# A change to a kernel

A Trainium2 kernel in Tile for eight cores. Each change is traced through the code before it is run; then its result is given, and at the end why.

## The inputs

From the reference program:

~~~python
D_MODEL = 1024
BATCH = 1
SEQ = 512
DEPTH = 2
GRID_W = 64
CTX_LEN = 256
RET_HEADS = 4
RET_DIM = 64
RET_W = RET_HEADS * RET_DIM
RET_CHUNK = 128
MLA_HEADS = 8
MLA_NOPE = 64
MLA_ROPE = 32
MLA_V = 64
MLA_Q_RANK = 256
MLA_KV_RANK = 128
MLA_W = MLA_HEADS * MLA_V
POOL_GROUPS = 4
POOL_WINDOWS = (2, 4, 8, 16)
POOL_W = D_MODEL - RET_W - MLA_W
POOL_GDIM = POOL_W // POOL_GROUPS
MIX_W = RET_W + MLA_W + POOL_W
IN_SIZES = (RET_W, RET_W, RET_W, RET_W, MLA_Q_RANK, MLA_KV_RANK, MLA_ROPE, POOL_W)
IN_W = sum(IN_SIZES)
D_FF = 4 * D_MODEL
Q_BLOCK = 128
ROPE_BASE = 10000.0
EPS = 1e-6
kernel_name = "hybrid_retention_mla_pool_dit"
_drawn_inputs = setup_float32
def setup_float32(seed: int = 0) -> dict:
    key = jax.random.key(0)
    ks = jax.random.split(key, 20)
    f32 = jnp.float32
    def nrm(k, shape, fan_in):
        return jax.random.normal(k, shape, f32) * (fan_in ** -0.5)
    def gain(k, shape):
        return 1.0 + 0.02 * jax.random.normal(k, shape, f32)
    base = 1.0 - 2.0 ** (-5.0 - jnp.arange(RET_HEADS, dtype=f32))
    logit = jnp.log(base) - jnp.log1p(-base)
    ret_decay_logit = jnp.broadcast_to(logit, (DEPTH, 2, RET_HEADS)) + 0.1 * jax.random.normal(ks[12], (DEPTH, 2, RET_HEADS), f32)
    return {
        "x": jax.random.normal(ks[0], (BATCH, SEQ, D_MODEL), f32),
        "c": jax.random.normal(ks[1], (BATCH, D_MODEL), f32),
        "ctx": jax.random.normal(ks[2], (BATCH, CTX_LEN, D_MODEL), f32),
        "c_ctx": jax.random.normal(ks[3], (D_MODEL,), f32),
        "w_ada": nrm(ks[4], (DEPTH, D_MODEL, 6 * D_MODEL), D_MODEL),
        "b_ada": 0.01 * jax.random.normal(ks[5], (DEPTH, 6 * D_MODEL), f32),
        "norm_mix": gain(ks[6], (DEPTH, D_MODEL)),
        "w_in": nrm(ks[7], (DEPTH, D_MODEL, IN_W), D_MODEL),
        "q_norm": gain(ks[8], (DEPTH, MLA_Q_RANK)),
        "w_uq": nrm(ks[9], (DEPTH, MLA_Q_RANK, MLA_HEADS * (MLA_NOPE + MLA_ROPE)), MLA_Q_RANK),
        "kv_norm": gain(ks[10], (DEPTH, MLA_KV_RANK)),
        "w_ukv": nrm(ks[11], (DEPTH, MLA_KV_RANK, MLA_HEADS * (MLA_NOPE + MLA_V)), MLA_KV_RANK),
        "ret_decay_logit": ret_decay_logit,
        "w_pool": nrm(ks[13], (DEPTH, POOL_GROUPS, POOL_GDIM, POOL_GDIM), POOL_GDIM),
        "pool_scale": 1.0 + 0.1 * jax.random.normal(ks[14], (DEPTH, POOL_W), f32),
        "w_out": nrm(ks[15], (DEPTH, MIX_W, D_MODEL), MIX_W),
        "norm_mlp": gain(ks[16], (DEPTH, D_MODEL)),
        "w_ff1": nrm(ks[17], (DEPTH, D_MODEL, D_FF), D_MODEL),
        "w_ff2": nrm(ks[18], (DEPTH, D_FF, D_MODEL), D_FF),
        "norm_final": gain(ks[19], (D_MODEL,)),
    }
def setup_float32(seed=0):
    import zlib
    import numpy as np
    out = dict(_drawn_inputs(seed))
    spreads = {}
    factors = {'norm_mix': 4.255, 'q_norm': 8.0, 'kv_norm': 8.0, 'norm_mlp': 2.839, 'norm_final': 2.899}
    for name, (base, spread) in spreads.items():
        noise = np.random.default_rng([zlib.crc32(name.encode()), seed]).standard_normal(out[name].shape)
        drawn = base * np.exp(spread * noise) if base else spread * noise
        out[name] = __import__('jax').numpy.asarray(drawn.astype(out[name].dtype))
    for name, factor in factors.items():
        out[name] = (out[name] * factor).astype(out[name].dtype)
    return out
def setup_inputs():
    return {k: jnp.asarray(v).astype(jnp.bfloat16) for k, v in setup_float32(0).items()}
~~~

## The kernel

This version passes the check below. Parts that the changes do not touch are left out, as marked.

~~~python
from contextlib import ExitStack
import numpy as np
import concourse.bass as bass
from concourse import mybir
from concourse.masks import make_identity
BF = mybir.dt.bfloat16
F32 = mybir.dt.float32
H16 = mybir.dt.float16
A = mybir.AluOpType
AF = mybir.ActivationFunctionType
X = mybir.AxisListType.X
EPS = 1e-6
def input_shard_spec():
    ax = ("core_a", "core_b", "hbm")
    return {
        "x": (None, ax, None),
        "ctx": (None, ax, None),
        "c": (None, ax),
        "c_ctx": (ax,),
        "w_ada": (None, ax, None),
        "w_ff1": (None, None, ax),
        "w_ff2": (None, ax, None),
    }
def _f16(a):
    return np.ascontiguousarray(a).astype(np.float16)
def _angles(dim):
    n = dim // 4
    inv = 10000.0 ** (-np.arange(n, dtype=np.float64) / n)
    t = np.arange(512)
    row, col = t // 64, t % 64
    return np.concatenate([row[:, None] * inv, col[:, None] * inv], axis=-1)
def _tables():
# ... lines 33 to 46 left out
    band = np.zeros((8, 128, 1280))
    for r in range(8):
        half, g = 1 - r // 4, r % 4
        w = (2, 4, 8, 16)[g]
        for length, n, off in ((512, 256, 0), (256, 128, 1024)):
            m = np.zeros((length, n))
            for i in range(n):
                t = half * n + i
                lo, hi = max(t - w // 2, 0), min(t - w // 2 + w, length)
                m[lo:hi, i] = 1.0 / (hi - lo)
                m[t, i] -= 1.0
            nt = length // 128
            band[r, :, off:off + nt * n] = m.reshape(nt, 128, n).transpose(1, 0, 2).reshape(128, nt * n)
    fin = np.zeros((128, 368), np.float32)
    for p in range(128):
        fin[p, 112 + p % 16] = 1.0
        fin[p, 240:][np.arange(128) % 16 == p % 16] = 1.0 / 1024
    return fin, _f16(qk), _f16(q), _f16(kpe), _f16(perm), _f16(band)
def kernel(tc, ins, outs):
    nc = tc.nc
# ... lines 67 to 79 left out
    sb = es.enter_context(tc.sbuf_pool(name="sb", bufs=1))
    psa = es.enter_context(tc.psum_pool(name="psa", bufs=2))
    psb = es.enter_context(tc.psum_pool(name="psb", bufs=4))
    V, S, T, G, SP = nc.vector, nc.scalar, nc.tensor, nc.gpsimd, nc.sync
    sync_dep = mybir.DependencyInfo(mybir.DependencyClass.Sync, mybir.DependencyReason.DATA)
    pid = nc.partition_id()
    hf = pid // 4
    hd = pid % 4
    def after(i, *deps):
        for d in deps:
            tc.add_manual_dep(i.ins, d.ins.name, sync_dep, reason="pace")
        return i
    WARM = {0: 1, 3: 5, 9: 2, 15: 1, 17: 1, 51: 9, 56: 7, 92: 2, 125: 7, 129: 6}
    nps = [0]
    def fill(t):
        for _ in range(WARM.get(nps[0], 0)):
            T.matmul(t[:, 0:512], lhsT=wz[:, 0:128], rhs=wz[:], start=True, stop=True)
        nps[0] += 1
        return t
    def pA():
        return fill(psa.tile([128, 1024], F32, name=f"pA{nps[0]}_", tag="A"))
    def pB():
        return fill(psb.tile([128, 512], F32, name=f"pB{nps[0]}_", tag="B"))
    def st(shape, dt, name, l=""):
        return sb.tile(shape, dt, name=f"{name}{l}", tag=name)
    es.enter_context(tc.manual_schedule())
    rows1 = sb.tile([128, 128], BF, name="rows1")
    rows2 = sb.tile([14, 128], BF, name="rows2")
    crow = sb.tile([2, 128], BF, name="crow")
    ada = sb.tile([128, 6144], BF, name="ada")
    xt = sb.tile([96, 1024], BF, name="xt")
    wAg = sb.tile([128, 8, 256], BF, name="wAg")
    wAc = sb.tile([128, 8, 416], BF, name="wAc")
    wB = sb.tile([128, 8, 256], BF, name="wB")
    wuq = sb.tile([128, 2, 128], BF, name="wuq")
    wukv = sb.tile([128, 128], BF, name="wukv")
    wout = sb.tile([128, 8, 1024], BF, name="wout")
    w1 = sb.tile([128, 8, 512], BF, name="w1")
    w2 = sb.tile([128, 4, 1024], BF, name="w2")
    tabqk = sb.tile([128, 1024], H16, name="tabqk")
    tabq = sb.tile([128, 512], H16, name="tabq")
    tabk = sb.tile([128, 64], H16, name="tabk")
    perm = sb.tile([128, 128], H16, name="perm")
    band = sb.tile([128, 1280], H16, name="band")
    hbase = sb.tile([128, 2], F32, name="hbase")
    dec = sb.tile([1, 16], BF, name="dec")
    pscale = sb.tile([128, 2], BF, name="pscale")
    wpool = sb.tile([64, 2, 64], BF, name="wpool")
    def win(l):
        return ins["w_in"][l].rearrange("(k p) n -> p k n", p=128)
    def load_wac(l, k0, k1):
        return SP.dma_start(out=wAc[:, k0:k1], in_=win(l)[:, k0:k1, 1024:1440])
    def load_wag(l):
        return SP.dma_start(out=wAg[:], in_=win(l)[:, :, 768:1024])
    def load_wb(l, c, src):
        return SP.dma_start(out=wB[:, :, c:c + 64], in_=win(l)[:, :, bass.ds(hd * 64 + src, 64)])
    def load_small(l):
        src = ins["w_uq"][l].rearrange("(k p) n -> p k n", p=128)
        a = SP.dma_start(out=wuq[:, :, 0:96], in_=src[:, :, bass.ds(pid * 96, 96)])
        b = SP.dma_start(out=wukv[:], in_=ins["w_ukv"][l, :, bass.ds(pid * 128, 128)])
        return a, b
    def load_wout(l, i):
        src = ins["w_out"][l]
        if i < 2:
            return SP.dma_start(out=wout[0:64, 4 * i:4 * i + 4, :], in_=src[256 + 256 * i:512 + 256 * i, :].rearrange("(r p) n -> p r n", p=64))
        off = hf * 768 if i == 2 else 768 - hf * 768
        return SP.dma_start(out=wout[64:128, 4 * i - 8:4 * i - 4, :], in_=src[bass.ds(off, 256), :].rearrange("(r p) n -> p r n", p=64))
    def load_w1(l, k0, k1):
        return SP.dma_start(out=w1[:, k0:k1, :], in_=ins["w_ff1"][l].rearrange("(k p) n -> p k n", p=128)[:, k0:k1, :])
    def load_w2(l, k0, k1):
        return SP.dma_start(out=w2[:, k0:k1, :], in_=ins["w_ff2"][l].rearrange("(k p) n -> p k n", p=128)[:, k0:k1, :])
    def load_ada(l, j0, j1):
        return SP.dma_start(out=ada[:, j0 * 1024:j1 * 1024], in_=ins["w_ada"][l, :, j0 * 1024:j1 * 1024])
# ... lines 153 to 155 left out
    S.dma_start(out=xt[0:64, :], in_=ins["x"][0])
    S.dma_start(out=xt[64:96, :], in_=ins["ctx"][0])
    S.preload_act_table_set("natural_log_exp_and_others")
    SP.dma_start(out=tabqk[:], in_=d_qk[:, :])
    S.dma_start(out=dec[:], in_=ins["ret_decay_logit"][:, :, :].rearrange("l d h -> (l d h)").unsqueeze(0))
# ... lines 161 to 168 left out
    ident = sb.tile([128, 128], BF, name="ident")
    make_identity(nc, ident[:])
    eps = sb.tile([128, 1], F32, name="eps")
    V.memset(eps[:], EPS)
    wz = sb.tile([128, 512], BF, name="wz")
    V.memset(wz[:], 0.0)
    ones = {}
    for n in (1024, 256, 128, 64):
        ones[n] = sb.tile([128, 128], BF, name=f"ones{n}")
        V.memset(ones[n][:], 1.0 / n)
    one_row = sb.tile([1, 128], BF, name="one_row")
    V.memset(one_row[:], 1.0)
    mxz = sb.tile([128, 6, 97], H16, name="mxz")
    vv = sb.tile([128, 6, 128], H16, name="vv")
    hL = sb.tile([128, 8, 512], H16, name="hL")
    hC = sb.tile([128, 8, 256], H16, name="hC")
    cL = sb.tile([128, 3, 512], H16, name="cL")
    cC = sb.tile([128, 3, 256], H16, name="cC")
    kf = sb.tile([128, 768], H16, name="kf")
    mixr = [sb.tile([128, 8, t], H16, name=f"mixr{t}") for t in (96, 64)]
    LATP = ((0, 3), (3, 6), (6, 8))
    CTXP = ((0, 4), (4, 8))
    ffrL = [sb.tile([128, 8, (b - a) * 64], H16, name=f"ffrL{a}") for a, b in LATP]
    ffrC = [sb.tile([128, 8, (b - a) * 32], H16, name=f"ffrC{a}") for a, b in CTXP]
    modg = [sb.tile([128, 8, n], F32, name=f"modg{i}") for i, n in enumerate((32, 64, 96))]
    ofin = [wout[:, j, :].rearrange("p (b c) -> p b c", b=8) for j in range(4)]
    shared = [hL[:], hC[:], cL[:], cC[:], kf[64:96], wout[:]] + [t[:] for t in mixr + ffrL + ffrC + modg]
    io = sb.tile([128, 1280], H16, name="io")
    G.iota(io[:, 0:1024].rearrange("p (a b) -> p a b", a=4), [[-128, 4], [1, 256]], base=0, channel_multiplier=-1, allow_small_or_imprecise_dtypes=True)
    G.iota(io[:, 1024:1280].rearrange("p (a b) -> p a b", a=2), [[-128, 2], [1, 128]], base=0, channel_multiplier=-1, allow_small_or_imprecise_dtypes=True)
    iof = sb.tile([128, 512], H16, name="iof")
    G.iota(iof[:].rearrange("p (a b) -> p a b", a=2), [[-128, 2], [1, 256]], base=256, channel_multiplier=-1, allow_small_or_imprecise_dtypes=True)
    iob = sb.tile([128, 512], H16, name="iob")
    G.iota(iob[:].rearrange("p (a b) -> p a b", a=2), [[128, 2], [-1, 256]], base=512, channel_multiplier=1, allow_small_or_imprecise_dtypes=True)
    V.memset(kf[96:97, :], 1.0)
    G.memset(mxz[:], 0.0)
    G.memset(vv[:, :, 64:128], 1.0)
    cc = es.enter_context(tc.collective(replica_groups=[list(range(8))], shared_outs=shared, sems=48))
    sems = list(cc.sems)
    def send(dst, src, repeat=None, rearrange=None, sync=None, sizes=None):
        s = sems.pop(0)
        inc = cc.remote_dma_broadcast_einops(dst, src, remote_sem=s, repeat=repeat, rearrange=rearrange, sizes=sizes)
        trig = cc.last_trigger
        cc.wait_inc(s, inc, acquire=[dst if sync is None else sync])
        return trig
    def send_tok(dst, src):
        n = dst.shape[2]
        return send(dst.rearrange("p k (r t) -> p k r t", r=8), src, repeat="R p k t -> S p k R t", sync=dst)
    pt = psb.tile([128, 144], BF, name="ptr", tag="B")
    T.transpose(pt[:, 142:144], crow[:], ident[0:2, 0:2])
    cT = sb.tile([128, 144], F32, name="cT")
    V.tensor_copy(cT[:, 142:144], pt[:, 142:144])
    nfin = cT[:, 128:136]
    sc = sb.tile([128, 2], F32, name="sc")
    S.activation(sc[:], cT[:, 142:144], AF.Exp, scale=-1.0)
    V.tensor_scalar(sc[:], sc[:], 1.0, None, A.add)
    V.reciprocal(sc[:], sc[:])
    scb = sb.tile([128, 2], H16, name="scb")
    V.tensor_tensor(scb[:], sc[:], cT[:, 142:144], A.mult)
    modf = [sb.tile([128, 6, 8, 2], F32, name=f"modf{l}") for l in range(2)]
    ms_inst = []
    def mods_send(j0, j1, dst):
        p = pB()
        n = (j1 - j0) * 16
        for m in range(j0 * 8, j1 * 8):
            o = (m - j0 * 8) * 2
            T.matmul(p[:, o:o + 2], lhsT=ada[:, m * 128:(m + 1) * 128], rhs=scb[:], start=True, stop=True)
        ms = st([128, n], F32, f"ms{n}")
        ms_inst.append(V.tensor_copy(ms[:], p[:, 0:n]))
        return send(dst[:], ms[:], repeat="R p f -> S p R f")
    def mods_recv(l, j0, j1, dst):
        n = (j1 - j0) * 16
        mv = modf[l][:, j0:j1].rearrange("p j k g -> p (j k g)")
        V.tensor_reduce(mv, dst[:].rearrange("p r c -> p c r"), axis=X, op=A.add)
        m3 = modf[l][:, j0:j1].rearrange("p j k g -> p (j k) g")
        bb = cT[:, 48 * l + j0 * 8:48 * l + j1 * 8].unsqueeze(2).to_broadcast([128, n // 2, 2])
        V.tensor_tensor(m3, m3, bb, A.add)
    def make_gain(l, j, c0, name):
        g = sb.tile([128, 8, 2], F32, name=name)
        nb = cT[:, c0:c0 + 8].unsqueeze(2).to_broadcast([128, 8, 2])
        V.scalar_tensor_tensor(g[:], modf[l][:, j], 1.0, nb, A.add, A.mult)
        return g
    TT = (64, 32)
    C0 = (0, 64)
    x = [sb.tile([128, 8, n], F32, name=f"x{n}") for n in TT]
    xg = [sb.tile([128, 8, n], F32, name=f"xg{n}") for n in TT]
    sq = [sb.tile([128, 8, n], BF, name=f"sq{n}") for n in TT]
    h = [sb.tile([128, 8, n], H16, name=f"h{n}") for n in TT]
    def build_lg():
        pd = pB()
        T.matmul(pd[:, 0:16], lhsT=one_row[:], rhs=dec[:], start=True, stop=True)
        V.tensor_copy(dsel[:].unsqueeze(2), pd[:, 0:16].rearrange("p (a h) -> p a h", h=4)[:, :, bass.ds(hd, 1)])
        S.activation(dab[:], dsel[:], AF.Abs)
        S.activation(dab[:], dab[:], AF.Exp, scale=-1.0)
        S.activation(dab[:], dab[:], AF.Ln, bias=1.0)
    def build_lg2():
        V.scalar_tensor_tensor(lg[:], dsel[:], 0.0, dab[:], A.min, A.subtract)
        V.tensor_scalar(nlg[:], lg[:], -1.0, None, A.mult)
        V.tensor_scalar(lgb[:], lg[:], hbase[:, 0:1], None, A.mult)
        lgb1 = lgb[:].rearrange("p (l d) -> p l d", d=2)[:, :, 1]
        V.tensor_scalar(lgb1, lgb1, -1.0, None, A.mult)
    dsel = sb.tile([128, 4], F32, name="dsel")
    dab = sb.tile([128, 4], F32, name="dab")
    lg = sb.tile([128, 4], F32, name="lg")
    nlg = sb.tile([128, 4], F32, name="nlg")
    lgb = sb.tile([128, 4], F32, name="lgb")
    dpos = sb.tile([128, 1280], H16, name="dpos")
    def build_pos(op, dst):
        for lo, hi, c in ((0, 1024, 0), (1024, 1280, 1)):
            V.tensor_scalar(dst[:, lo:hi], io[:, lo:hi], hbase[:, c:c + 1], 0.0, A.add, op)
    D = [sb.tile([128, 1792], H16, name="D")] * 2
    E1 = sb.tile([128, 1280], H16, name="E1")
    E2 = sb.tile([128, 1280], H16, name="E2")
    E3 = sb.tile([128, 1024], H16, name="E3")
    def decay_exp_a(l):
        n = 1280 if l == 0 else 1024
        S.activation(E1[:, 0:n], dpos[:, 0:n], AF.Exp, scale=lg[:, 2 * l:2 * l + 1])
        S.activation(E2[:, 0:n], io[:, 0:n], AF.Exp, scale=nlg[:, 2 * l + 1:2 * l + 2])
    def decay_exp_b(l):
        S.activation(E3[:, 0:512], iof[:], AF.Exp, scale=lg[:, 2 * l:2 * l + 1], bias=lgb[:, 2 * l:2 * l + 1])
        S.activation(E3[:, 512:1024], iob[:], AF.Exp, scale=lg[:, 2 * l + 1:2 * l + 2], bias=lgb[:, 2 * l + 1:2 * l + 2])
    def decay_mul(l):
        e = G
        e.tensor_tensor(D[l][:, 0:1024], E1[:, 0:1024], E2[:, 0:1024], A.mult)
        if l == 0:
            e.tensor_tensor(D[l][:, 1536:1792], E1[:, 1024:1280], E2[:, 1024:1280], A.mult)
    def decay_add(l):
        G.tensor_tensor(D[l][:, 1024:1536], E3[:, 0:512], E3[:, 512:1024], A.add)
    px = psb.tile([128, 8, 96], BF, name="px", tag="B")
    for k in range(8):
        T.transpose(px[:, k, :], xt[:, k * 128:(k + 1) * 128], ident[0:96, 0:96])
    for g in range(2):
        S.copy(x[g][:], px[:, :, C0[g]:C0[g] + TT[g]])
    for g in range(2):
        S.activation(sq[g][:], x[g][:], AF.Square)
    mods_send(0, 2, modg[0])
    build_lg()
    build_pos(A.max, dpos)
    build_pos(A.min, io)
    build_lg2()
    after(load_wac(0, 4, 8), ms_inst[0])
    load_wb(0, 0, 0)
    load_wb(0, 64, 256)
    SP.dma_start(out=tabk[64:128, :], in_=d_kpe[bass.ds(pid, 1)].rearrange("o p n -> (o p) n"))
    pn = pB()
    for g in range(2):
        for k in range(8):
            T.matmul(pn[:, C0[g]:C0[g] + TT[g]], lhsT=ones[1024][:], rhs=sq[g][:, k, :], start=k == 0, stop=k == 7)
    r0 = st([128, 96], F32, "rn")
    S.activation(r0[:], pn[:, 0:96], AF.Ln, bias=eps[:])
    S.activation(r0[:], r0[:], AF.Exp, scale=-0.5)
    T.transpose(pt[:, 0:128], rows1[:], ident[:])
    T.transpose(pt[:, 128:142], rows2[:], ident[0:14, 0:14])
    S.copy(cT[:, 0:142], pt[:, 0:142])
    for g in range(2):
        c = slice(C0[g], C0[g] + TT[g])
        V.tensor_tensor(xg[g][:], x[g][:], r0[:, c].unsqueeze(1).to_broadcast([128, 8, TT[g]]), A.mult)
    def norm_sq(g, k0, k1, gain, eng=None):
        S.activation(sq[g][:, k0:k1], x[g][:, k0:k1], AF.Square)
        (eng or V).tensor_tensor(xg[g][:, k0:k1], x[g][:, k0:k1], gain[:, k0:k1, g:g + 1].to_broadcast([128, k1 - k0, TT[g]]), A.mult)
    def norm_sum(pn, g, k0, k1, off=None):
        o = C0[g] if off is None else off
        for k in range(k0, k1):
            T.matmul(pn[:, o:o + TT[g]], lhsT=ones[1024][:], rhs=sq[g][:, k, :], start=k == 0, stop=k == 7)
    def norm_rstd(pn, g, off=None):
        o = C0[g] if off is None else off
        r = st([128, TT[g]], F32, f"rn{g}")
        S.activation(r[:], pn[:, o:o + TT[g]], AF.Ln, bias=eps[:])
        S.activation(r[:], r[:], AF.Exp, scale=-0.5)
        return r
    def norm_apply(r, g, k0, k1, shift):
        shp = [128, k1 - k0, TT[g]]
        V.tensor_tensor(xg[g][:, k0:k1], xg[g][:, k0:k1], r[:].unsqueeze(1).to_broadcast(shp), A.mult)
        V.tensor_tensor(h[g][:, k0:k1], xg[g][:, k0:k1], shift[:, k0:k1, g:g + 1].to_broadcast(shp), A.add)
        dst = (hL, hC)[g]
        return send_tok(dst[:, k0:k1], h[g][:, k0:k1])
    silug = sb.tile([128, 4, 96], H16, name="silug")
    def prep_weights(l):
        wk2 = st([128, 8, 64], BF, "wk2", l)
        V.tensor_copy(wk2[:, :, 0:32], wAc[:, :, 384:416])
        V.tensor_copy(wk2[:, :, 32:48], wAc[:, :, 400:416])
        V.tensor_copy(wk2[:, :, 48:64], wAc[:, :, 384:400])
        return wk2
    def prep_uq():
        V.tensor_copy(wuq[:, :, 96:112], wuq[:, :, 80:96])
        V.tensor_copy(wuq[:, :, 112:128], wuq[:, :, 64:80])
    def prep_vm(l):
        wvm = st([128, 8], F32, "wvm", l)
        V.tensor_reduce(wvm[:], wB[:, :, 128:192], axis=X, op=A.add)
        V.tensor_scalar(wvm[:], wvm[:], 1.0 / 64.0, None, A.mult)
        return wvm
    def prep_v(l, wvm, eng, mid=None):
        wvu = st([128, 8, 128], H16, "wvu", l)
        G.tensor_copy(wvu[:, :, 64:128], wB[:, :, 192:256])
        if mid:
            mid()
        eng.tensor_tensor(wvu[:, :, 0:64], wB[:, :, 128:192], wvm[:].unsqueeze(2).to_broadcast([128, 8, 64]), A.subtract)
        return wvu
    kt_inst = []
    wd = psa.tile([128, 1024], F32, name="wd", tag="A")
    def dum(n):
        for _ in range(n):
            T.matmul(wd[:, 0:512], lhsT=wz[:, 0:128], rhs=wz[:], start=True, stop=True)
    def own_mm(l, g, wk2):
        n = TT[g]
        ms = (2,) if l == 1 and g == 1 else (2, 0, 1)
# ... lines 375 to 380 left out
        sqc = st([128, 3, n], BF, f"sqc{n}", l)
        pcv = pc[:, 0:192].rearrange("p (m t) -> p m t", t=64)[:, :, 0:n]
        m0 = min(ms)
        S.activation(sqc[:, m0:3], pcv[:, m0:3], AF.Square)
        pk = pB()
        for k in range(8):
            T.matmul(pk[0:64, 0:n], lhsT=wk2[:, k, :], rhs=h[g][:, k, :], start=k == 0, stop=k == 7)
        return n, ms, m0, sqc, pcv, pk
    def own_stage(l, g, wk2):
        return own_red(l, g, own_mm(l, g, wk2))
    def own_red(l, g, parts):
        n, ms, m0, sqc, pcv, pk = parts
        p2 = pB()
        T.matmul(p2[:, 64:64 + n], lhsT=ones[128][:], rhs=sqc[:, 2], start=True, stop=True)
# ... lines 395 to 402 left out
        else:
            V.tensor_copy(kpx[64:96, :], pk[0:32, 0:n])
        rc = st([128, 2, n], F32, f"rc{n}", l)
        q0 = 0 if m0 == 0 else 1
        S.activation(rc[:, q0:2], p2[:, 0:128].rearrange("p (m t) -> p m t", t=64)[:, q0:2, 0:n], AF.Ln, bias=eps[:])
        S.activation(rc[:, q0:2], rc[:, q0:2], AF.Exp, scale=-0.5)
        cn = st([128, 3, n], H16, f"cn{n}", l)
        for m in ms:
            gcol = 136 + 2 * l + m if m < 2 else 140 + l
            V.scalar_tensor_tensor(cn[:, m], pcv[:, m], cT[:, gcol:gcol + 1], rc[:, m // 2], A.mult, A.mult)
        dst = (cL, cC)[g]
        send_tok(dst[:, m0:3], cn[:, m0:3])
        kd = kf[64:96, 0:512] if g == 0 else kf[64:96, 512:768]
        return send(kd.rearrange("p (r t) -> p r t", r=8), kpx[64:96, :], repeat="R p f -> S p R f", sync=kd)
    def gate_stage(l):
        pg = pB()
        for i in range(2):
            for g in range(2 - l):
                for k in range(8):
                    T.matmul(pg[:, i * 128 + C0[g]:i * 128 + C0[g] + TT[g]], lhsT=wAg[:, k, i * 128:i * 128 + 128], rhs=h[g][:, k, :], start=k == 0, stop=k == 7)
        Tq = 96 if l == 0 else 64
        pgv = pg[:, 0:256].rearrange("p (i t) -> p i t", t=128)[:, :, 0:Tq]
        sg_ = st([128, 2, 96], F32, "sg", l)
        sg = sg_[:, :, 0:Tq]
        S.activation(sg, pgv, AF.Exp, scale=-1.0)
        S.activation(sg, sg, AF.Ln, bias=1.0)
        S.activation(sg, sg, AF.Exp, scale=-1.0)
        sv = silug[64:128, :, 0:Tq].rearrange("p (i e) t -> p e i t", e=2)
        for e in range(2):
            V.tensor_tensor(sv[:, e], pgv[e * 64:e * 64 + 64], sg[e * 64:e * 64 + 64], A.mult)
    qscale = 96.0 ** -0.5
    class Mix:
        pass
    def qk_lat(M, parts=((0, 8),), mid=None):
        l = M.l
        qk = pB()
        for i, (k0, k1) in enumerate(parts):
            if i:
                mid()
            for k in range(k0, k1):
                T.matmul(qk[:], lhsT=wB[:, k, 0:128], rhs=hL[:, k, :], start=k == 0, stop=k == 7)
        M.qks = st([128, 512], H16, "qks", l)
        S.copy(M.qks[:], qk[:])
        M.qh = st([64, 384], H16, "qh", l)
        M.kh = st([64, 768], H16, "kh", l)
    def qk_rope(M):
        pp = pB()
        T.matmul(pp[:], lhsT=perm[:], rhs=M.qks[:], start=True, stop=True)
        rt1 = st([128, 512], H16, "rt1", M.l)
        rt2 = st([128, 512], H16, "rt2", M.l)
        V.tensor_tensor(rt1[:], M.qks[:], tabqk[:, 0:512], A.mult)
        V.tensor_tensor(rt2[:], pp[:], tabqk[:, 512:1024], A.mult)
        V.tensor_tensor(M.qh[:, 0:256], rt1[0:64, bass.ds(hf * 256, 256)], rt2[0:64, bass.ds(hf * 256, 256)], A.add)
        V.tensor_tensor(M.kh[:, 0:512], rt1[64:128, :], rt2[64:128, :], A.add)
    def qk_ctx(M):
        qk = pB()
        for k in range(8):
            T.matmul(qk[:, 0:256], lhsT=wB[:, k, 0:128], rhs=hC[:, k, :], start=k == 0, stop=k == 7)
        S.copy(M.kh[:, 512:768], qk[64:128, 0:256])
        if M.l == 0:
            S.mul(M.qh[:, 256:384], qk[0:64, bass.ds(hf * 128, 128)], 0.125)
    def v_proj(M, t0, t1):
        vu = pB()
        for t in range(t0, t1):
            for k in range(8):
                lt = hL[:, k, t * 128:t * 128 + 128] if t < 4 else hC[:, k, t * 128 - 512:t * 128 - 384]
                T.matmul(vu[:, (t - t0) * 128:(t - t0) * 128 + 128], lhsT=lt, rhs=M.wvu[:, k, :], start=k == 0, stop=k == 7)
        S.copy(M.vus[:, t0:t1], vu[:, 0:(t1 - t0) * 128].rearrange("p (a b) -> p a b", b=128))
    def mla_lat(M):
        l = M.l
        qa = pB()
        for m in range(2):
            T.matmul(qa[:], lhsT=wuq[:, m, :], rhs=cL[:, m, :], start=m == 0, stop=m == 1)
        kn = pB()
        T.matmul(kn[0:64, :], lhsT=wukv[:, 0:64], rhs=cL[:, 2, :], start=True, stop=True)
        pv = pB()
        for t in range(4):
            T.matmul(pv[:, t * 64:t * 64 + 64], lhsT=cL[:, 2, t * 128:t * 128 + 128], rhs=wukv[:, 64:128], start=True, stop=True)
        M.qf = st([128, 768], H16, "qf", l)
        qt = st([128, 512], F32, "qt", l)
        S.mul(M.qf[0:64, 0:512], qa[0:64, :], qscale)
        V.tensor_tensor(qt[64:128, :], qa[64:128, :], tabq[64:128, :], A.mult)
        V.tensor_tensor(M.qf[64:96, 0:512], qt[64:96, :], qt[96:128, :], A.add)
        S.copy(kf[0:64, 0:512], kn[0:64, :])
        S.copy(vv[:, 0:4, 0:64], pv[:, 0:256].rearrange("p (a b) -> p a b", b=64))
    def mla_ctx(M):
        kn = pB()
        T.matmul(kn[0:64, 0:256], lhsT=wukv[:, 0:64], rhs=cC[:, 2, :], start=True, stop=True)
        S.copy(kf[0:64, 512:768], kn[0:64, 0:256])
        if M.l == 0:
            qa = pB()
            for m in range(2):
                T.matmul(qa[:, 0:256], lhsT=wuq[:, m, :], rhs=cC[:, m, :], start=m == 0, stop=m == 1)
            S.mul(M.qf[0:96, 512:768], qa[0:96, 0:256], qscale)
        pv = pB()
        for t in range(2):
            T.matmul(pv[:, t * 64:t * 64 + 64], lhsT=cC[:, 2, t * 128:t * 128 + 128], rhs=wukv[:, 64:128], start=True, stop=True)
        S.copy(vv[:, 4:6, 0:64], pv[:, 0:128].rearrange("p (a b) -> p a b", b=64))
    def pool_stage(M):
        l = M.l
        n = 384 if l == 0 else 256
        pp = pB()
        for t in range(4):
            T.matmul(pp[0:64, 0:256], lhsT=M.vus[:, t, 64:128], rhs=band[:, t * 256:t * 256 + 256], start=t == 0, stop=t == 3)
        if l == 0:
            for t in range(2):
                T.matmul(pp[0:64, 256:384], lhsT=M.vus[:, 4 + t, 64:128], rhs=band[:, 1024 + t * 128:1152 + t * 128], start=t == 0, stop=t == 1)
        pls = st([64, 384], H16, "pls", l)
        S.copy(pls[:, 0:n], pp[0:64, 0:n])
        M.pls = pls
    def pool_out(M):
        l = M.l
        n = 384 if l == 0 else 256
        py = pB()
        if l == 0:
            V.tensor_copy(pscf[64:128, :], pscale[64:128, :])
        T.matmul(py[64:128, 0:n], lhsT=wpool[:, l, :], rhs=M.pls[:, 0:n], start=True, stop=True)
        V.tensor_scalar(M.mix[64:128, bass.ds(4 - hf * 4, 4), 0:64], py[64:128, 0:256].rearrange("p (r t) -> p r t", t=64), pscf[64:128, l:l + 1], None, A.mult)
        if l == 0:
            V.tensor_scalar(M.mix[64:128, bass.ds(4 - hf * 4, 4), 64:96], py[64:128, 256:384].rearrange("p (r t) -> p r t", t=32), pscf[64:128, l:l + 1], None, A.mult)
    def scores(M, t):
        s = pA()
        lq = M.qf[0:96, t * 128:t * 128 + 128]
        if t < 4:
            T.matmul(s[:, 0:512], lhsT=lq, rhs=kf[0:96, 0:512], start=True, stop=True)
            T.matmul(s[:, 512:768], lhsT=lq, rhs=kf[0:96, 512:768], start=True, stop=True)
        else:
            T.matmul(s[:, 0:256], lhsT=lq, rhs=kf[0:96, 512:768], start=True, stop=True)
        n = 768 if t < 4 else 256
        V.tensor_reduce(mxz[:, t, 96:97], s[:, 0:n], axis=X, op=A.max)
    def max_row(M, i):
        p = pB()
        for u in range(2):
            T.matmul(p[0:97, u * 128:u * 128 + 128], lhsT=mxz[:, 2 * i + u, :], rhs=ident[:], start=True, stop=True)
        S.mul(M.qf[96:97, i * 256:i * 256 + 256], p[96:97, 0:256], -1.0)
    def probs(M, i, jp):
        p = pB()
        for u in range(2):
            j = 2 * jp + u
            T.matmul(p[:, u * 256:u * 256 + 256], lhsT=kf[0:97, j * 128:j * 128 + 128], rhs=M.qf[0:97, i * 256:i * 256 + 256], start=True, stop=True)
        pv = p[:].rearrange("p (u q) -> p u q", u=2)
        if i < 2:
            S.activation(M.PT[i][:, 2 * jp:2 * jp + 2, :], pv, AF.Exp)
        else:
            S.activation(M.PTc[:], pv, AF.Exp)
    def pv_mm(M, i):
        po = M.pos[i] = (pA() if i < 2 else pB())[:, 0:256]
        if i < 2:
            for t in range(6):
                T.matmul(po, lhsT=vv[:, t, :], rhs=M.PT[i][:, t, :], start=t == 0, stop=t == 5)
        else:
            for t in range(2):
                T.matmul(po, lhsT=vv[:, 4 + t, :], rhs=M.PTc[:, t, :], start=t == 0, stop=t == 1)
    def pv_out(M, i):
        po = M.pos[i]
        rl = M.rl[i][64:128, :]
        V.reciprocal(rl, po[64:128])
        if i < 2:
            dst, n = M.mix[0:64, 4 * i:4 * i + 4, 0:64], 64
        else:
            dst, n = M.mix[0:64, :, 64:96], 32
        V.tensor_tensor(dst, po[0:64].rearrange("p (r t) -> p r t", t=n), rl.rearrange("p (r t) -> p r t", t=n), A.mult)
    def ret_scores(M, i):
        s = pB()
        if i < 3:
            for u in range(2):
                t = 2 * i + u
                T.matmul(s[:, u * 256:u * 256 + 256], lhsT=M.kh[:, t * 128:t * 128 + 128], rhs=M.qh[:, 0:256], start=True, stop=True)
            V.tensor_tensor(M.SA[:, i * 512:i * 512 + 512], s[:], D[M.l][:, i * 512:i * 512 + 512], A.mult)
        else:
            for u in range(2):
                T.matmul(s[:, u * 128:u * 128 + 128], lhsT=M.kh[:, 512 + u * 128:640 + u * 128], rhs=M.qh[:, 256:384], start=True, stop=True)
            V.tensor_tensor(M.SA[:, 1536:1792], s[:, 0:256], D[M.l][:, 1536:1792], A.mult)
    def ret_pv(M):
        L0 = M.l == 0
        M.pr = pr = pB()
        for t in range(6):
            T.matmul(pr[64:128, 0:256], lhsT=M.vus[:, t, 0:64], rhs=M.SA[:, t * 256:t * 256 + 256], start=t == 0, stop=t == 5)
        if L0:
            for t in range(2):
                T.matmul(pr[64:128, 256:384], lhsT=M.vus[:, 4 + t, 0:64], rhs=M.SA[:, 1536 + t * 128:1664 + t * 128], start=t == 0, stop=t == 1)
        n = 384 if L0 else 256
        M.sqr = st([128, 384], BF, "sqr", M.l)
        S.activation(M.sqr[64:128, 0:n], pr[64:128, 0:n], AF.Square)
    def ret_out(M):
        L0 = M.l == 0
        n = 384 if L0 else 256
        pw = pB()
        T.matmul(pw[64:128, 0:n], lhsT=ones[64][64:128, 0:64], rhs=M.sqr[64:128, 0:n], start=True, stop=True)
        rr = st([128, 384], F32, "rr", M.l)
        S.activation(rr[64:128, 0:n], pw[64:128, 0:n], AF.Ln, bias=eps[64:128])
        S.activation(rr[64:128, 0:n], rr[64:128, 0:n], AF.Exp, scale=-0.5)
        mix, pr = M.mix, M.pr
        V.tensor_tensor(mix[64:128, bass.ds(hf * 4, 4), 0:64], pr[64:128, 0:256].rearrange("p (r t) -> p r t", t=64), rr[64:128, 0:256].rearrange("p (r t) -> p r t", t=64), A.mult)
        if L0:
            V.tensor_tensor(mix[64:128, bass.ds(hf * 4, 4), 64:96], pr[64:128, 256:384].rearrange("p (r t) -> p r t", t=32), rr[64:128, 256:384].rearrange("p (r t) -> p r t", t=32), A.mult)
    def new_mix(l):
        M = Mix()
        M.l = l
        M.pos = {}
        M.mix = st([128, 8, 96 if l == 0 else 64], H16, f"mix{l}")
        M.vus = st([128, 6, 128], H16, "vus", l)
        M.PT = [st([128, 6, 256], H16, f"PT{i}", l) for i in range(2)]
        M.PTc = st([128, 2, 256], H16, "PTc", l) if l == 0 else None
        M.SA = st([128, 1792], H16, "SA", l)
        M.rl = [st([128, 256], F32, f"rl{i}", l) for i in range(3 - l)]
        return M
    def attend0(M, mods_a, mods_b):
# ... lines 611 to 629 left out
            probs(M, 1, jp)
        max_row(M, 2)
        ret_pv(M)
        pv_mm(M, 0)
        probs(M, 2, 2)
        pv_out(M, 0)
        pool_stage(M)
        ret_out(M)
        pv_mm(M, 1)
        pv_out(M, 1)
        pv_mm(M, 2)
        pool_out(M)
        mods_a()
        pv_out(M, 2)
        trig = send(mixr[0][:], M.mix[:], rearrange="R p S f -> S p R f")
        return trig, mods_b()
    def attend1(M):
# ... lines 647 to 661 left out
        pool_stage(M)
        pv_mm(M, 0)
        ret_pv(M)
        pv_out(M, 0)
        pool_out(M)
        pv_mm(M, 1)
        ret_out(M)
        pv_out(M, 1)
        return send(mixr[1][:], M.mix[:], rearrange="R p S f -> S p R f")
    def out_proj(l, gain2):
        L0 = l == 0
        Tq = 96 if L0 else 64
        gs = (0, 1) if L0 else (0,)
        mr = mixr[l]
        V.tensor_tensor(mr[64:128, bass.ds(hf * 4, 4), :], mr[64:128, bass.ds(hf * 4, 4), :], silug[64:128, :, 0:Tq], A.mult)
        pn = pA()
        def tail(mp):
            for g in gs:
                norm_sq(g, 2 * mp, 2 * mp + 2, gain2, G if mp < 3 else V)
                norm_sum(pn, g, 2 * mp, 2 * mp + 2, off=512 * g)
# ... lines 682 to 701 left out
    def relu2(act, m, c, p):
        S.activation(act[:, m, c], p, AF.Relu, scale=1.0 / 16.0)
        V.tensor_tensor(act[:, m, c], act[:, m, c], act[:, m, c], A.mult)
    def w1_piece(act, m, g):
        p = pB()
        n, src, c = (512, hL, slice(0, 512)) if g == 0 else (256, hC, slice(512, 768))
        for k in range(8):
            T.matmul(p[:, 0:n], lhsT=w1[:, k, m * 128:m * 128 + 128], rhs=src[:, k, :], start=k == 0, stop=k == 7)
        relu2(act, m, c, p[:, 0:n])
    def w1_lat(act):
        pa = pA()
        for k in range(8):
            for m in range(2):
                T.matmul(pa[:, m * 512:m * 512 + 512], lhsT=w1[:, k, m * 128:m * 128 + 128], rhs=hL[:, k, :], start=k == 0, stop=k == 7)
        for m in range(2):
            relu2(act, m, slice(0, 512), pa[:, m * 512:m * 512 + 512])
        w1_piece(act, 2, 0)
        w1_piece(act, 3, 0)
    def w2_piece(rhs, n, m, dst, scale, alt):
        p = pB()
        for k in range(4):
            T.matmul(p[:, 0:n], lhsT=w2[:, k, m * 128:m * 128 + 128], rhs=rhs(k), start=k == 0, stop=k == 3)
        pv = p[:, 0:n].rearrange("p (r t) -> p r t", r=8)
        if alt:
            V.tensor_scalar(dst, pv, scale, None, A.mult)
        else:
            S.activation(dst, pv, AF.Copy, scale=scale)
    def ff_send(dst, src):
        return send(dst, src.rearrange("p r m t -> p r (m t)"), rearrange="R p S f -> S p R f")
    def ff_reduce(fr, g, a, b, n, tok):
        pz = pA()
        for r in range(8):
            T.matmul(pz[:, 0:(b - a) * n], lhsT=ident[:], rhs=fr[:, r, :], start=r == 0, stop=r == 7)
        xv = x[g][:, a:b, tok:tok + n]
        V.tensor_tensor(xv, pz[:, 0:(b - a) * n].rearrange("p (m t) -> p m t", t=n), xv, A.add)
    def scale2(l):
        g2s = st([128, 8, 2], F32, "g2s", l)
        V.tensor_scalar(g2s[:], modf[l][:, 5], 256.0, None, A.mult)
        return g2s
    def ffn0(g2s, wk2):
# ... lines 742 to 744 left out
        M = new_mix(1)
        M.wvu = prep_v(1, prep_vm(1), V)
# ... lines 747 to 765 left out
        def ctx_w2(m):
            q = m // 4
            w2_piece(cin, 256, m, fsC[q][:, :, m - 4 * q], g2s[:, m, 1:2], False)
            if m % 4 == 3:
                ff_send(ffrC[q][:], fsC[q][:])
# ... lines 771 to 791 left out
        for m in range(4, 8):
            ctx_w2(m)
        own_stage(1, 0, wk2)
        ff_reduce(ffrC[0], 1, 0, 4, 32, 0)
        norm_sq(1, 0, 4, gain)
        def mid():
            ff_reduce(ffrC[1], 1, 4, 8, 32, 0)
            norm_sum(pn, 1, 0, 4)
            norm_sq(1, 4, 8, gain)
        qk_lat(M, ((0, 4), (4, 8)), mid)
        norm_sum(pn, 1, 4, 8)
        r = norm_rstd(pn, 1)
        norm_apply(r, 1, 0, 8, sh)
        mla_lat(M)
        trig = own_stage(1, 1, wk2)
        qk_rope(M)
        gate_stage(1)
        v_proj(M, 0, 2)
        v_proj(M, 2, 4)
        return M, trig, gain_2
    def ffn1():
        act = st([128, 4, 768], H16, "act", 1)
        def flip_a(src, name):
            tmp = sb.tile([128, 8, 16], F32, name=f"{name}f")
            V.tensor_copy(tmp[:], src)
            return tmp
        def flip_b(tmp, name):
            p = pB()
            T.transpose(p[:, 0:128], tmp[:].rearrange("p k t -> p (k t)"), ident32[:])
            dst = sb.tile([128, 128], F32, name=name)
            S.copy(dst[:], p[:, 0:128])
            return dst
        fsrc = [(x[0][:, :, 16 * j:16 * j + 16], f"xt{j}") for j in range(4)]
        fsrc += [(g2r[:].unsqueeze(2).to_broadcast([128, 8, 16]), "g2t"), (nfin.unsqueeze(2).to_broadcast([128, 8, 16]), "nft")]
        ftmp = [flip_a(*f) for f in fsrc]
        def relu1(m, p):
            av = act[:, m, 0:512]
            S.activation(av.rearrange("p (j s t) -> p s j t", j=4, s=8), p.rearrange("p (s j t) -> p s j t", s=8, j=4), AF.Relu, scale=1.0 / 16.0)
            V.tensor_tensor(av, av, av, A.mult)
        pa = pA()
# ... lines 832 to 843 left out
        fs = [sb.tile([128, 1024], H16, name=f"fsF{j}", tag=("fsL0", "fsL3", "fsL6", "fsC0")[j]) for j in range(4)]
        fr = [t[:].rearrange("p r f -> p (r f)")[:, 0:1024] for t in (ffrL[0], ffrL[1], ffrL[2], ffrC[0])]
        zs = {}
        def w2t(j, hh):
            p = pB()
            for k in range(4):
                T.matmul(p[:], lhsT=act[:, k, j * 128:j * 128 + 128], rhs=w2[:, k, hh * 512:hh * 512 + 512], start=k == 0, stop=k == 3)
            if hh == 0:
                S.copy(fs[j][:, 0:512], p[:])
            else:
                V.tensor_copy(fs[j][:, 512:1024], p[:])
                send(fr[j], fs[j][:], rearrange="R (S t) f -> S (R t) f", sizes={"t": 16})
# ... lines 856 to 868 left out
        def fin(j):
            z = pA()
            T.matmul(z[:, 0:1], lhsT=avg[:], rhs=zs[j][:], start=True, stop=True)
            r = st([128, 1], F32, f"rf{j}")
            S.activation(r[:], z[:, 0:1], AF.Ln, bias=eps[:])
            S.activation(r[:], r[:], AF.Exp, scale=-0.5)
            fo = st([128, 128], BF, f"fo{j}")
            V.tensor_scalar(fo[:], xt_[j][:], r[:], None, A.mult)
            send(ofin[j], fo[:], repeat="R (b t) c -> S (R t) b c", sizes={"t": 16})
        w2t(0, 0)
# ... lines 879 to 896 left out
            eng.dma_start(out=ov[j], in_=wout[:, j, :])
    pscf = sb.tile([128, 2], F32, name="pscf")
    mods_recv(0, 0, 2, modg[0])
    gain1 = make_gain(0, 1, 96, "gain1_0")
    trig_h = None
    for k0, k1, g in ((0, 4, 0), (4, 8, 0), (0, 8, 1)):
        shp = [128, k1 - k0, TT[g]]
        V.tensor_tensor(xg[g][:, k0:k1], xg[g][:, k0:k1], gain1[:, k0:k1, g:g + 1].to_broadcast(shp), A.mult)
        V.tensor_tensor(h[g][:, k0:k1], xg[g][:, k0:k1], modf[0][:, 0, k0:k1, g:g + 1].to_broadcast(shp), A.add)
        if k0 == 4:
            wk2 = prep_weights(0)
        if g == 0:
            t_ = send_tok(hL[:, k0:k1], h[0][:, k0:k1])
            trig_h = trig_h or t_
    decay_exp_a(0)
    decay_mul(0)
    after(load_small(0)[0], trig_h)
    SP.dma_start(out=tabq[64:128, :], in_=d_q[:, :])
    SP.dma_start(out=perm[:], in_=d_perm[:, :])
    trig_c = own_stage(0, 0, wk2)
    own_stage(0, 1, wk2)
    send_tok(hC[:], h[1][:])
    after(load_wb(0, 128, 512), trig_c)
    load_wb(0, 192, 1440)
    load_wag(0)
    prep_uq()
    M = new_mix(0)
    decay_exp_b(0)
    decay_add(0)
    qk_lat(M)
    mla_lat(M)
    qk_rope(M)
    M.wvu = prep_v(0, prep_vm(0), G)
    qk_ctx(M)
    mla_ctx(M)
    load_ada(0, 2, 4)
    load_ada(0, 4, 6)
    SP.dma_start(out=band[:], in_=d_band[bass.ds(pid, 1)].rearrange("o p n -> (o p) n"))
    for l in range(2):
        SP.dma_start(out=pscale[64:128, l:l + 1], in_=ins["pool_scale"][l, bass.ds(hd * 64, 64)].unsqueeze(1))
        SP.dma_start(out=wpool[:, l, :], in_=ins["w_pool"][l, bass.ds(hd, 1)].rearrange("o p n -> (o p) n"))
    for i in range(4):
        load_wout(0, i)
    load_wac(1, 0, 8)
    sel = sb.tile([128, 240], H16, name="sel")
    avg = sb.tile([128, 128], F32, name="avg")
    ident32 = sb.tile([128, 128], F32, name="ident32")
    def mods_a():
        mods_send(2, 6, modg[1])
        for k in range(2):
            load_w1(0, 4 * k, 4 * k + 4)
    def mods_b():
        mods_recv(0, 2, 6, modg[1])
        return make_gain(0, 4, 112, "gain2_0")
# ... lines 951 to 963 left out
    SP.dma_start(out=avg[:], in_=d_avg[:, :])
    G.tensor_copy(ident32[:], ident[:])
    load_w2(0, 2, 4)
    wk2 = prep_weights(1)
    prep_uq()
    M, trig, gain2 = ffn0(scale2(0), wk2)
# ... lines 970 to 975 left out
    g2r = sb.tile([128, 8], F32, name="g2r")
# ... lines 977 to 981 left out
~~~

## The check

Each version is built for the chip and then run in the instruction-level simulator with its race detector on. The run must end, and the outputs must be finite and agree with the reference within bounds. A version can fail by a data race, a semaphore race, a deadlock, NaN or inf, wrong values, a read of memory that it has not written, or a refusal by the build. The simulator fills memory that was never written with NaN and refuses most reads of bytes that still belong to an earlier tile. Tile gives a tile its slot at its first write; tiles of one tag take their slots in the order in which the code first writes them, while other ready work may be reordered; a deadlock over slots is found when the kernel is built.

## Change 1, to the kernel above

~~~diff
--- before.py
+++ after.py
@@ -89,7 +89,7 @@
         for d in deps:
             tc.add_manual_dep(i.ins, d.ins.name, sync_dep, reason="pace")
         return i
-    WARM = {0: 1, 3: 5, 9: 2, 15: 1, 17: 1, 51: 9, 56: 7, 92: 2, 125: 7, 129: 6}
+    WARM = {0: 1, 3: 5, 9: 2, 51: 9, 56: 9, 92: 2, 125: 7, 129: 6}
     nps = [0]
     def fill(t):
         for _ in range(WARM.get(nps[0], 0)):
@@ -218,7 +218,8 @@
     T.transpose(pt[:, 142:144], crow[:], ident[0:2, 0:2])
     cT = sb.tile([128, 144], F32, name="cT")
     V.tensor_copy(cT[:, 142:144], pt[:, 142:144])
-    nfin = cT[:, 128:136]
+    cT2 = sb.tile([128, 14], F32, name="cT2")
+    nfin = cT2[:, 0:8]
     sc = sb.tile([128, 2], F32, name="sc")
     S.activation(sc[:], cT[:, 142:144], AF.Exp, scale=-1.0)
     V.tensor_scalar(sc[:], sc[:], 1.0, None, A.add)
@@ -304,7 +305,6 @@
     mods_send(0, 2, modg[0])
     build_lg()
     build_pos(A.max, dpos)
-    build_pos(A.min, io)
     build_lg2()
     after(load_wac(0, 4, 8), ms_inst[0])
     load_wb(0, 0, 0)
@@ -318,11 +318,11 @@
     S.activation(r0[:], pn[:, 0:96], AF.Ln, bias=eps[:])
     S.activation(r0[:], r0[:], AF.Exp, scale=-0.5)
     T.transpose(pt[:, 0:128], rows1[:], ident[:])
-    T.transpose(pt[:, 128:142], rows2[:], ident[0:14, 0:14])
-    S.copy(cT[:, 0:142], pt[:, 0:142])
-    for g in range(2):
+    S.copy(cT[:, 0:128], pt[:, 0:128])
+    def norm0(g):
         c = slice(C0[g], C0[g] + TT[g])
         V.tensor_tensor(xg[g][:], x[g][:], r0[:, c].unsqueeze(1).to_broadcast([128, 8, TT[g]]), A.mult)
+    norm0(0)
     def norm_sq(g, k0, k1, gain, eng=None):
         S.activation(sq[g][:, k0:k1], x[g][:, k0:k1], AF.Square)
         (eng or V).tensor_tensor(xg[g][:, k0:k1], x[g][:, k0:k1], gain[:, k0:k1, g:g + 1].to_broadcast([128, k1 - k0, TT[g]]), A.mult)
@@ -408,8 +408,8 @@
         S.activation(rc[:, q0:2], rc[:, q0:2], AF.Exp, scale=-0.5)
         cn = st([128, 3, n], H16, f"cn{n}", l)
         for m in ms:
-            gcol = 136 + 2 * l + m if m < 2 else 140 + l
-            V.scalar_tensor_tensor(cn[:, m], pcv[:, m], cT[:, gcol:gcol + 1], rc[:, m // 2], A.mult, A.mult)
+            gcol = 8 + 2 * l + m if m < 2 else 12 + l
+            V.scalar_tensor_tensor(cn[:, m], pcv[:, m], cT2[:, gcol:gcol + 1], rc[:, m // 2], A.mult, A.mult)
         dst = (cL, cC)[g]
         send_tok(dst[:, m0:3], cn[:, m0:3])
         kd = kf[64:96, 0:512] if g == 0 else kf[64:96, 512:768]
@@ -445,12 +445,14 @@
         S.copy(M.qks[:], qk[:])
         M.qh = st([64, 384], H16, "qh", l)
         M.kh = st([64, 768], H16, "kh", l)
+    def rope_a(M):
+        M.rt1 = st([128, 512], H16, "rt1", M.l)
+        V.tensor_tensor(M.rt1[:], M.qks[:], tabqk[:, 0:512], A.mult)
     def qk_rope(M):
         pp = pB()
         T.matmul(pp[:], lhsT=perm[:], rhs=M.qks[:], start=True, stop=True)
-        rt1 = st([128, 512], H16, "rt1", M.l)
+        rt1 = M.rt1
         rt2 = st([128, 512], H16, "rt2", M.l)
-        V.tensor_tensor(rt1[:], M.qks[:], tabqk[:, 0:512], A.mult)
         V.tensor_tensor(rt2[:], pp[:], tabqk[:, 512:1024], A.mult)
         V.tensor_tensor(M.qh[:, 0:256], rt1[0:64, bass.ds(hf * 256, 256)], rt2[0:64, bass.ds(hf * 256, 256)], A.add)
         V.tensor_tensor(M.kh[:, 0:512], rt1[64:128, :], rt2[64:128, :], A.add)
@@ -498,17 +500,21 @@
         for t in range(2):
             T.matmul(pv[:, t * 64:t * 64 + 64], lhsT=cC[:, 2, t * 128:t * 128 + 128], rhs=wukv[:, 64:128], start=True, stop=True)
         S.copy(vv[:, 4:6, 0:64], pv[:, 0:128].rearrange("p (a b) -> p a b", b=64))
+    def mixview(t, l, lo, hi):
+        Tq = 96 if l == 0 else 64
+        return t[lo:hi, 0:4 * Tq].rearrange("p (r t) -> p r t", t=Tq)
     def pool_stage(M):
         l = M.l
         n = 384 if l == 0 else 256
         pp = pB()
+        pv = mixview(pp, l, 0, 64)
         for t in range(4):
-            T.matmul(pp[0:64, 0:256], lhsT=M.vus[:, t, 64:128], rhs=band[:, t * 256:t * 256 + 256], start=t == 0, stop=t == 3)
+            T.matmul(pv[:, :, 0:64], lhsT=M.vus[:, t, 64:128], rhs=band[:, t * 256:t * 256 + 256].rearrange("p (r t) -> p r t", t=64), start=t == 0, stop=t == 3)
         if l == 0:
             for t in range(2):
-                T.matmul(pp[0:64, 256:384], lhsT=M.vus[:, 4 + t, 64:128], rhs=band[:, 1024 + t * 128:1152 + t * 128], start=t == 0, stop=t == 1)
+                T.matmul(pv[:, :, 64:96], lhsT=M.vus[:, 4 + t, 64:128], rhs=band[:, 1024 + t * 128:1152 + t * 128].rearrange("p (r t) -> p r t", t=32), start=t == 0, stop=t == 1)
         pls = st([64, 384], H16, "pls", l)
-        S.copy(pls[:, 0:n], pp[0:64, 0:n])
+        V.tensor_copy(pls[:, 0:n], pp[0:64, 0:n])
         M.pls = pls
     def pool_out(M):
         l = M.l
@@ -517,9 +523,7 @@
         if l == 0:
             V.tensor_copy(pscf[64:128, :], pscale[64:128, :])
         T.matmul(py[64:128, 0:n], lhsT=wpool[:, l, :], rhs=M.pls[:, 0:n], start=True, stop=True)
-        V.tensor_scalar(M.mix[64:128, bass.ds(4 - hf * 4, 4), 0:64], py[64:128, 0:256].rearrange("p (r t) -> p r t", t=64), pscf[64:128, l:l + 1], None, A.mult)
-        if l == 0:
-            V.tensor_scalar(M.mix[64:128, bass.ds(4 - hf * 4, 4), 64:96], py[64:128, 256:384].rearrange("p (r t) -> p r t", t=32), pscf[64:128, l:l + 1], None, A.mult)
+        V.tensor_scalar(M.mix[64:128, bass.ds(4 - hf * 4, 4), :], mixview(py, l, 64, 128), pscf[64:128, l:l + 1], None, A.mult)
     def scores(M, t):
         s = pA()
         lq = M.qf[0:96, t * 128:t * 128 + 128]
@@ -556,7 +560,8 @@
     def pv_out(M, i):
         po = M.pos[i]
         rl = M.rl[i][64:128, :]
-        V.reciprocal(rl, po[64:128])
+        S.activation(rl, po[64:128], AF.Ln)
+        S.activation(rl, rl, AF.Exp, scale=-1.0)
         if i < 2:
             dst, n = M.mix[0:64, 4 * i:4 * i + 4, 0:64], 64
         else:
@@ -576,11 +581,12 @@
     def ret_pv(M):
         L0 = M.l == 0
         M.pr = pr = pB()
+        pv = mixview(pr, M.l, 64, 128)
         for t in range(6):
-            T.matmul(pr[64:128, 0:256], lhsT=M.vus[:, t, 0:64], rhs=M.SA[:, t * 256:t * 256 + 256], start=t == 0, stop=t == 5)
+            T.matmul(pv[:, :, 0:64], lhsT=M.vus[:, t, 0:64], rhs=M.SA[:, t * 256:t * 256 + 256].rearrange("p (r t) -> p r t", t=64), start=t == 0, stop=t == 5)
         if L0:
             for t in range(2):
-                T.matmul(pr[64:128, 256:384], lhsT=M.vus[:, 4 + t, 0:64], rhs=M.SA[:, 1536 + t * 128:1664 + t * 128], start=t == 0, stop=t == 1)
+                T.matmul(pv[:, :, 64:96], lhsT=M.vus[:, 4 + t, 0:64], rhs=M.SA[:, 1536 + t * 128:1664 + t * 128].rearrange("p (r t) -> p r t", t=32), start=t == 0, stop=t == 1)
         n = 384 if L0 else 256
         M.sqr = st([128, 384], BF, "sqr", M.l)
         S.activation(M.sqr[64:128, 0:n], pr[64:128, 0:n], AF.Square)
@@ -593,9 +599,7 @@
         S.activation(rr[64:128, 0:n], pw[64:128, 0:n], AF.Ln, bias=eps[64:128])
         S.activation(rr[64:128, 0:n], rr[64:128, 0:n], AF.Exp, scale=-0.5)
         mix, pr = M.mix, M.pr
-        V.tensor_tensor(mix[64:128, bass.ds(hf * 4, 4), 0:64], pr[64:128, 0:256].rearrange("p (r t) -> p r t", t=64), rr[64:128, 0:256].rearrange("p (r t) -> p r t", t=64), A.mult)
-        if L0:
-            V.tensor_tensor(mix[64:128, bass.ds(hf * 4, 4), 64:96], pr[64:128, 256:384].rearrange("p (r t) -> p r t", t=32), rr[64:128, 256:384].rearrange("p (r t) -> p r t", t=32), A.mult)
+        V.tensor_tensor(mix[64:128, bass.ds(hf * 4, 4), :], mixview(pr, M.l, 64, 128), mixview(rr, M.l, 64, 128), A.mult)
     def new_mix(l):
         M = Mix()
         M.l = l
@@ -633,9 +637,9 @@
         pv_mm(M, 0)
         probs(M, 2, 2)
         pv_out(M, 0)
+        pv_mm(M, 1)
         pool_stage(M)
         ret_out(M)
-        pv_mm(M, 1)
         pv_out(M, 1)
         pv_mm(M, 2)
         pool_out(M)
@@ -804,6 +808,7 @@
         norm_apply(r, 1, 0, 8, sh)
         mla_lat(M)
         trig = own_stage(1, 1, wk2)
+        rope_a(M)
         qk_rope(M)
         gate_stage(1)
         v_proj(M, 0, 2)
@@ -903,17 +908,20 @@
         shp = [128, k1 - k0, TT[g]]
         V.tensor_tensor(xg[g][:, k0:k1], xg[g][:, k0:k1], gain1[:, k0:k1, g:g + 1].to_broadcast(shp), A.mult)
         V.tensor_tensor(h[g][:, k0:k1], xg[g][:, k0:k1], modf[0][:, 0, k0:k1, g:g + 1].to_broadcast(shp), A.add)
-        if k0 == 4:
+        if g == 1:
             wk2 = prep_weights(0)
+            norm0(1)
         if g == 0:
             t_ = send_tok(hL[:, k0:k1], h[0][:, k0:k1])
             trig_h = trig_h or t_
-    decay_exp_a(0)
-    decay_mul(0)
+    T.transpose(pt[:, 128:142], rows2[:], ident[0:14, 0:14])
+    S.copy(cT2[:], pt[:, 128:142])
+    S.activation(E1[:], dpos[:], AF.Exp, scale=lg[:, 0:1])
     after(load_small(0)[0], trig_h)
     SP.dma_start(out=tabq[64:128, :], in_=d_q[:, :])
     SP.dma_start(out=perm[:], in_=d_perm[:, :])
     trig_c = own_stage(0, 0, wk2)
+    build_pos(A.min, io)
     own_stage(0, 1, wk2)
     send_tok(hC[:], h[1][:])
     after(load_wb(0, 128, 512), trig_c)
@@ -921,14 +929,18 @@
     load_wag(0)
     prep_uq()
     M = new_mix(0)
-    decay_exp_b(0)
-    decay_add(0)
+    S.activation(E2[:], io[:], AF.Exp, scale=nlg[:, 1:2])
+    decay_mul(0)
+    S.activation(E3[:, 0:512], iof[:], AF.Exp, scale=lg[:, 0:1], bias=lgb[:, 0:1])
     qk_lat(M)
+    rope_a(M)
     mla_lat(M)
     qk_rope(M)
     M.wvu = prep_v(0, prep_vm(0), G)
+    mla_ctx(M)
     qk_ctx(M)
-    mla_ctx(M)
+    S.activation(E3[:, 512:1024], iob[:], AF.Exp, scale=lg[:, 1:2], bias=lgb[:, 1:2])
+    decay_add(0)
     load_ada(0, 2, 4)
     load_ada(0, 4, 6)
     SP.dma_start(out=band[:], in_=d_band[bass.ds(pid, 1)].rearrange("o p n -> (o p) n"))
~~~

### Trace

**Step 1. The hunks in order.**
- `WARM` loses keys 15 and 17, and key 56 goes from 7 to 9. Only the filler matmuls before a tile's real writes change.
- New tile `cT2` [128,14] F32. `nfin` now reads `cT2[:, 0:8]`.
- `build_pos(A.min, io)` is removed from the early part.
- The `rows2` transpose moves late, the copy into `cT` shrinks to 128 columns, and the two-trip `xg` loop becomes `norm0(g)` with only `norm0(0)` called there.
- `own_red` takes its gain columns from `cT2`, at 8+2l+m or 12+l.
- `rope_a` is split off from `qk_rope`, leaving `M.rt1`.
- `mixview` gives an (r, t) layout to PSUM tiles in `pool_stage`, `pool_out`, `ret_pv` and `ret_out`. The `pls` copy goes to Vector.
- `pv_out` replaces the reciprocal by Ln and Exp on Scalar.
- In `attend0`, `pv_mm(M, 1)` moves before `pool_stage`. In `ffn0`, `rope_a` is added.
- In the layer-0 loop the condition becomes `g == 1` and `norm0(1)` is added. Afterwards come the `rows2` transpose, `cT2`, `E1` and a late `io` minimum.
- The layer-0 decay work is spread out, and `mla_ctx` precedes `qk_ctx`.

**Step 2. WARM.** The number of `pA`/`pB` calls is not altered by the edits. `fill` writes columns 0:512 of a fresh tile with `start=True`, from zeroed `wz`. The tile's first real matmul also carries `start=True`, so it overwrites. The values do not depend on the counts.

**Step 3. cT2 columns.** The old columns were 128:136 for `nfin`, 136+2l+m and 140+l. Subtracting 128 gives 0:8, 8+2l+m and 12+l. For l=1, m=1 this is 11, and for l=1, m=2 it is 13, the last of 14. Does any printed reader still use `cT` at 128..141? `mods_recv` reads 48l+8·j0 to 48l+8·j1, at most 96. `make_gain` reads 96:104 and 112:120 in the printed calls. None does. `S.copy(cT2[:], pt[:, 128:142])` precedes `own_stage(0, 0, wk2)` in the code, so `own_red` finds the bytes written. `nfin` is read in `ffn1`, later still.

**Step 4. Lifetime of pt.** Could holding `pt` longer starve tag B, which has four slots? The allocations up to the loop are `pt`, `px`, the `mods_send` tile, `pd` and `pn`. `pn` was already allocated in the kernel above before the last transposes into `pt`, so it takes a slot freed by another tile. Between `pn` and the new late transpose the printed lines make no further `pB()` call: `mods_recv`, `make_gain`, `prep_weights` and `send_tok` make none. So the longer life does not block a slot.

**Step 5. The xg split.** Who writes `xg[1]` first? `xg = [sb.tile([128, 8, n], F32, name=f"xg{n}") for n in TT]` only names the tiles. Before the change, the loop `for g in range(2)` wrote both `xg[0]` and `xg[1]` as x·r0. Now only `norm0(0)` runs there, writing `xg64`. `norm_sq` also writes `xg`, but it is only defined here, and its printed calls are in `out_proj` and `ffn0`, after this point.

The loop runs over `((0, 4, 0), (4, 8, 0), (0, 8, 1))`.
- Trip 1: k 0..3, g=0. `xg[0][:, 0:4]` is multiplied by the gain; `norm0(0)` had written it. `h[0]` is written, then sent.
- Trip 2: k 4..7, g=0. The same for the other half. The condition `g == 1` is false.
- Trip 3: k 0..7, g=1. The first statement is `V.tensor_tensor(xg[g][:, k0:k1], xg[g][:, k0:k1], gain1[...], A.mult)`, which reads all of `xg[1]`, [128, 8, 32]. The second writes `h[1]` from `xg[1]`. Only after both does `if g == 1:` run `wk2 = prep_weights(0)` and `norm0(1)`.

Does the hunk place the `if` before the multiply? It does not: the context lines with `gain1` and `modf[0][:, 0, ...]` stand above `if g == 1:`. Can the scheduler move `norm0(1)` ahead? Dependencies follow the traced order; `norm0(1)` overwrites `xg[1]` after those reads, so it must stay behind them. No printed line writes `xg96`-like aliases either: the tile named `xg32` has its own tag and one buffer.

So the multiply reads 8·32·4 = 1024 bytes per partition that nothing has written, and it is also the tile's first write. This does not depend on timing.

**Step 6. What would follow from it.** With NaN fill, `xg[1]` times gain is NaN, `h[1]` is NaN, and `send_tok(hC[:], h[1][:])` spreads it. `norm0(1)` then writes x·r0 too late to be used. NaN would be a consequence, while the fault itself is the read of unwritten bytes.

**Step 7. mixview.** For l=0, `t[lo:hi, 0:384]` becomes (4, 96). The latent group writes t 0:64 of each r, and the context group 64:96. The columns are disjoint and sit in one bank of 512 fp32. The second group's `start=True` clears the bits of the bank, as the Trainium skill's PSUM page states, but keeps the data, and the first group has already ended with `stop` at t=3 or t=5. `pls` keeps the same column order, and `wpool` acts per column, so `py` has it too. `sqr`, `pw` and `rr` follow. The target `M.mix[64:128, ds(.., 4), :]` is [64, 4, 96], which matches. For l=1, Tq is 64 and 256 columns are used.

**Step 8. pv_out.** `po[64:128]` holds softmax denominators, at least near 1 because the row maximum is subtracted. Ln is then finite, and Exp with scale −1 gives the reciprocal closely. Scalar may read PSUM and write SBUF.

**Step 9. Decay order.** `dpos` is built from the raw `io` before `build_pos(A.min, io)`, and `E1` reads `dpos`. `E2` comes after the minimum. `decay_mul(0)` follows both, and `decay_add(0)` follows both halves of `E3`. `lg`, `nlg` and `lgb` are ready from `build_lg2()`.

**Step 10. The other moves.** `rope_a` follows `qk_lat`, which creates `M.qks`, and precedes `qk_rope` in both printed sequences. `pv_mm(M, 1)` follows `probs(M, 1, jp)` and `pv_out(M, 0)`. `mla_ctx` reads `cC` and writes `M.qf`, created by the earlier `mla_lat`. The left-out parts of `attend0` hide the full use of tag A, which is left open.

**Step 11. Weighing.** The remaining places close in the printed lines or stay open only in unseen ones. The third trip's read of `xg[1]` before `norm0(1)` is certain on every schedule and comes early in the kernel. The forecast is a read of never-written memory, with NaN as the nearest alternative label should the read itself go unreported.

Verdict before the run: it reads memory that it has not written, or goes out of bounds (chance of passing: 2 in 100).

### Result

The version read memory that it had not written, or went out of bounds.

~~~text
concourse.bass_interp.WorkerFailure: Worker process crashed during simulation: 1 (exit code 1), 2 (exit code 1), 3 (exit code 1), 4 (exit code 1), 5 (exit code 1), 6 (exit code 1), 7 (exit code 1), 8 (exit code 1)
Worker 1 raised RuntimeError: Attempt to read data for sbuf tensor xg32_215 (id: 65) accessed memory that's uninitialized
(The other workers' errors are in this exception's `raised`, and on stderr.)
~~~

## Trying a fix

Step 5 found this fault. The message, printed for worker 1, names sbuf tensor `xg32_215`, which is `xg[1]` of 32 tokens; 215 and id 65 are only labels. A repair must run `norm0(1)` before the third trip's gain multiply; no other printed `xg` read lacks its writer.

~~~diff
--- before.py
+++ after.py
@@ -907,9 +907,9 @@
     for k0, k1, g in ((0, 4, 0), (4, 8, 0), (0, 8, 1)):
         shp = [128, k1 - k0, TT[g]]
-        V.tensor_tensor(xg[g][:, k0:k1], xg[g][:, k0:k1], gain1[:, k0:k1, g:g + 1].to_broadcast(shp), A.mult)
-        V.tensor_tensor(h[g][:, k0:k1], xg[g][:, k0:k1], modf[0][:, 0, k0:k1, g:g + 1].to_broadcast(shp), A.add)
         if g == 1:
             wk2 = prep_weights(0)
             norm0(1)
+        V.tensor_tensor(xg[g][:, k0:k1], xg[g][:, k0:k1], gain1[:, k0:k1, g:g + 1].to_broadcast(shp), A.mult)
+        V.tensor_tensor(h[g][:, k0:k1], xg[g][:, k0:k1], modf[0][:, 0, k0:k1, g:g + 1].to_broadcast(shp), A.add)
         if g == 0:
             t_ = send_tok(hL[:, k0:k1], h[0][:, k0:k1])
~~~

The third trip now writes all of `xg[1]` as x·r0 before the gain multiply reads it, and both latent sends still precede that work. `wk2` is still ready for `own_stage(0, 0, wk2)`. No tile, PSUM call or semaphore is added. What remains is a fault hidden behind the early stop, in the `mixview` groups, `pv_out` or the left-out part of `attend0`; the traced lines show none, so a pass is likely. Chance of passing: 88 in 100.

The patched version passed the check.

The run confirms that writing `xg[1]` before the gain multiply clears the message and that nothing hidden behind it fails the check; the patched version was not run on a chip. The patch cures the fault and keeps the late `norm0(1)`. It gives up having the context multiply and `h[1]` traced ahead of `prep_weights(0)`, which need not have moved. `norm0(1)` directly after `norm0(0)` would also mend it, a place untested with the other edits of the change.

## Why change 1 failed

The deciding rule is the check's own: a Vector multiply may not read memory before something has written it, and naming a tile writes nothing. Before the change, `for g in range(2):` wrote both `xg` tiles from `x[g]` and `r0` ahead of every reader, so the third trip was protected.

A chip would be harmed too (not run). By the code, `h[1]` would be built from leftover SBUF bytes instead of x·r0, `send_tok(hC[:], h[1][:])` would carry it to all eight cores, and the later `norm0(1)` result would miss `h[1]`.

The trace in hindsight. The forecast was right. Step 5 decided it and holds. In its remark that `xg32` "has its own tag and one buffer", the one buffer is the pool's printed `bufs=1`, while the tag is inferred from the tile's name; the finding needs neither. Step 10 left tag A open because part of `attend0` is left out. The patched version keeps every other edit of the change, so its pass settles step 10's doubt for the check and bears out the results reached in steps 2 to 4 and 7 to 9; it settles nothing about the chip.

To carry over. When a loop that initialised several tiles is split into per-tile calls moved later, run the consumer loop trip by trip and check that each tile's call stands before its first read, whether above it in the same trip, in an earlier trip or ahead of the loop.
